# Hybrid short-convolution and RG-LRU block with gated merge and gated FFN

A Trainium2 kernel in Tile, and a series of changes to it. Each change is traced through the code, then its result is given.

The kernel keeps channels on the 128 partitions and the 1024 tokens on the free axis, so each projection is a set of 128x128 weight blocks multiplied by activation blocks, eight where 1024 channels go in. Every fp32 operand of a projection is split into a `hi` and a `lo` float32r part, and `mm_k` adds three products per block in PSUM, where four two-bank tiles rotate. A list `items` holds weight loads and their consumers in order; each iteration loads up to `AHEAD = 2` entries, through three `raw` slots and two slots each of `whi` and `wlo`. ScalarE does activations and the high split, VectorE most evacuations, most convolution taps and the recurrent scan, GpSimd some elementwise work and DMA. Dependencies between engines and the reuse of slots come from the recorded reads and writes of each tile: a slot is released only after its last reader.

## The reference

~~~python
import jax, jax.numpy as jnp
from jax import lax
import numpy as np
D_MODEL = 1024
BATCH = 1
SEQ = 1024
DEPTH = 1
CHUNK = 64
CONV_WIDTH = D_MODEL
CONV_GROUPS = 16
CONV_K = 3
LRU_WIDTH = D_MODEL
LRU_HEADS = 16
LRU_HEAD_DIM = LRU_WIDTH // LRU_HEADS
LRU_CONV_K = 4
LRU_C = 8.0
D_FF = ((-(-8 * D_MODEL // 3)) + 255) // 256 * 256
RMS_EPS = 1e-6
IN_WIDTHS = (CONV_WIDTH, CONV_WIDTH, CONV_WIDTH, LRU_WIDTH, LRU_WIDTH, D_MODEL, D_MODEL)
IN_TOTAL = sum(IN_WIDTHS)
SPLIT_POINTS = tuple(int(v) for v in np.cumsum(IN_WIDTHS)[:-1])
kernel_name = "hybrid_shortconv_rglru_gated_merge"
def rmsnorm(x, g):
    xf = x.astype(jnp.float32)
    var = jnp.mean(xf * xf, axis=-1, keepdims=True)
    return (xf * lax.rsqrt(var + RMS_EPS) * g.astype(jnp.float32)).astype(x.dtype)
def causal_depthwise_conv(x, w, b=None):
    K = w.shape[0]
    S = x.shape[1]
    xp = jnp.pad(x, ((0, 0), (K - 1, 0), (0, 0)))
    y = xp[:, 0:S] * w[0]
    for k in range(1, K):
        y = y + xp[:, k:k + S] * w[k]
    if b is not None:
        y = y + b
    return y
def rg_lru(x, w_a, b_a, w_x, b_x, lam):
    Bsz, S, W = x.shape
    f32 = jnp.float32
    xf = x.astype(f32)
    xh = xf.reshape(Bsz, S, LRU_HEADS, LRU_HEAD_DIM)
    r = jax.nn.sigmoid(jnp.einsum('bshd,hde->bshe', xh, w_a.astype(f32)).reshape(Bsz, S, W) + b_a.astype(f32))
    i = jax.nn.sigmoid(jnp.einsum('bshd,hde->bshe', xh, w_x.astype(f32)).reshape(Bsz, S, W) + b_x.astype(f32))
    log_a = -LRU_C * r * jax.nn.softplus(-lam.astype(f32))
    a = jnp.exp(log_a)
    b = jnp.sqrt(-jnp.expm1(2.0 * log_a)) * (i * xf)
    n_chunks = S // CHUNK
    a_c = a.reshape(Bsz, n_chunks, CHUNK, W)
    b_c = b.reshape(Bsz, n_chunks, CHUNK, W)
    def combine(left, right):
        a_l, b_l = left
        a_r, b_r = right
        return a_l * a_r, a_r * b_l + b_r
    a_cum, h_loc = lax.associative_scan(combine, (a_c, b_c), axis=2)
    def step(h_prev, inp):
        a_cum_k, h_loc_k = inp
        h = h_loc_k + a_cum_k * h_prev[:, None, :]
        return h[:, -1], h
    h0 = jnp.zeros((Bsz, W), f32)
    _, hs = lax.scan(step, h0, (jnp.moveaxis(a_cum, 1, 0), jnp.moveaxis(h_loc, 1, 0)))
    return jnp.moveaxis(hs, 0, 1).reshape(Bsz, S, W).astype(x.dtype)
def setup_inputs(seed: int = 0) -> dict:
    key = jax.random.key(seed)
    ks = jax.random.split(key, 24)
    f32 = jnp.float32
    nrm = lambda k, shape, fan_in: jax.random.normal(k, shape, f32) * (fan_in ** -0.5)
    x = jax.random.normal(ks[0], (BATCH, SEQ, D_MODEL), f32)
    ln1_g = 1.0 + 0.02 * jax.random.normal(ks[1], (DEPTH, D_MODEL), f32)
    w_in = nrm(ks[2], (DEPTH, D_MODEL, IN_TOTAL), D_MODEL)
    conv_a_w = nrm(ks[3], (DEPTH, CONV_K, CONV_WIDTH), CONV_K)
    conv_b_w = nrm(ks[4], (DEPTH, LRU_CONV_K, LRU_WIDTH), LRU_CONV_K)
    conv_b_b = 0.02 * jax.random.normal(ks[5], (DEPTH, LRU_WIDTH), f32)
    lru_wa = nrm(ks[6], (DEPTH, LRU_HEADS, LRU_HEAD_DIM, LRU_HEAD_DIM), LRU_HEAD_DIM)
    lru_ba = 0.02 * jax.random.normal(ks[7], (DEPTH, LRU_WIDTH), f32)
    lru_wx = nrm(ks[8], (DEPTH, LRU_HEADS, LRU_HEAD_DIM, LRU_HEAD_DIM), LRU_HEAD_DIM)
    lru_bx = 0.02 * jax.random.normal(ks[9], (DEPTH, LRU_WIDTH), f32)
    u = jax.random.uniform(ks[10], (DEPTH, LRU_WIDTH), f32, 0.9, 0.999)
    s = u ** (1.0 / LRU_C)
    lru_lambda = jnp.log(s) - jnp.log1p(-s)
    w_out_a = nrm(ks[11], (DEPTH, CONV_WIDTH, D_MODEL), CONV_WIDTH)
    w_out_b = nrm(ks[12], (DEPTH, LRU_WIDTH, D_MODEL), LRU_WIDTH)
    gate_bias = 0.02 * jax.random.normal(ks[13], (DEPTH, 2, D_MODEL), f32)
    w_o = nrm(ks[14], (DEPTH, D_MODEL, D_MODEL), D_MODEL)
    ln2_g = 1.0 + 0.02 * jax.random.normal(ks[15], (DEPTH, D_MODEL), f32)
    w_ffn_gate = nrm(ks[16], (DEPTH, D_MODEL, D_FF), D_MODEL)
    w_ffn_up = nrm(ks[17], (DEPTH, D_MODEL, D_FF), D_MODEL)
    w_ffn_down = nrm(ks[18], (DEPTH, D_FF, D_MODEL), D_FF)
    final_g = 1.0 + 0.02 * jax.random.normal(ks[19], (D_MODEL,), f32)
    return {"x": x, "ln1_g": ln1_g, "w_in": w_in, "conv_a_w": conv_a_w,
            "conv_b_w": conv_b_w, "conv_b_b": conv_b_b, "lru_wa": lru_wa,
            "lru_ba": lru_ba, "lru_wx": lru_wx, "lru_bx": lru_bx,
            "lru_lambda": lru_lambda, "w_out_a": w_out_a, "w_out_b": w_out_b,
            "gate_bias": gate_bias, "w_o": w_o, "ln2_g": ln2_g,
            "w_ffn_gate": w_ffn_gate, "w_ffn_up": w_ffn_up,
            "w_ffn_down": w_ffn_down, "final_g": final_g}
def reference(x, ln1_g, w_in, conv_a_w, conv_b_w, conv_b_b, lru_wa, lru_ba,
              lru_wx, lru_bx, lru_lambda, w_out_a, w_out_b, gate_bias, w_o,
              ln2_g, w_ffn_gate, w_ffn_up, w_ffn_down, final_g):
    for l in range(DEPTH):
        h = rmsnorm(x, ln1_g[l])
        proj = h @ w_in[l]
        b_a, c_a, x_a, x_b, g_b, gate_a_logit, gate_b_logit = jnp.split(proj, SPLIT_POINTS, axis=-1)
        y_a = b_a * causal_depthwise_conv(c_a * x_a, conv_a_w[l])
        u_b = causal_depthwise_conv(x_b, conv_b_w[l], conv_b_b[l])
        y_b = rg_lru(u_b, lru_wa[l], lru_ba[l], lru_wx[l], lru_bx[l], lru_lambda[l])
        y_b = y_b * jax.nn.gelu(g_b)
        merged = (jax.nn.sigmoid(gate_a_logit + gate_bias[l, 0]) * (y_a @ w_out_a[l])
                  + jax.nn.sigmoid(gate_b_logit + gate_bias[l, 1]) * (y_b @ w_out_b[l]))
        x = x + merged @ w_o[l]
        h = rmsnorm(x, ln2_g[l])
        x = x + (jax.nn.silu(h @ w_ffn_gate[l]) * (h @ w_ffn_up[l])) @ w_ffn_down[l]
    return rmsnorm(x, final_g)
_drawn_inputs = setup_inputs
def setup_inputs(seed=0):
    import zlib
    import numpy as np
    out = dict(_drawn_inputs(seed))
    spreads = {}
    factors = {'ln1_g': 2.743,
     'lru_ba': 59.662,
     'lru_bx': 54.703,
     'gate_bias': 8.0,
     'ln2_g': 12.072,
     'final_g': 8.047,
     'conv_b_b': 4.791}
    for name, (base, spread) in spreads.items():
        noise = np.random.default_rng([zlib.crc32(name.encode()), seed]).standard_normal(out[name].shape)
        drawn = base * np.exp(spread * noise) if base else spread * noise
        out[name] = __import__('jax').numpy.asarray(drawn.astype(out[name].dtype))
    for name, factor in factors.items():
        out[name] = (out[name] * factor).astype(out[name].dtype)
    return out
~~~

## The kernel

This version passes the check below.

~~~python
from contextlib import ExitStack
import concourse.bass as bass
import concourse.tile as tile
from concourse import mybir
from concourse._compat import with_exitstack
F32 = mybir.dt.float32
F32R = mybir.dt.float32r
AF = mybir.ActivationFunctionType
ALU = mybir.AluOpType
P = 128
T = 1024
D = 1024
KT = D // P
HN = 512
NFF = 22
EPS = 1e-6
GROUPS = (5, 5, 5, 4, 3)
PIECES = ((0, 512), (512, 256), (768, 256))
V_CA, V_CB, V_CBB, V_BA, V_BX, V_LAM = 0, 24, 56, 64, 72, 80
V_GA, V_GB, V_G1, V_G2, V_GF = 88, 96, 104, 112, 120
NV = 128
C_B, C_C, C_X, C_XB, C_G, C_GA, C_GB = 0, 8, 16, 24, 32, 40, 48
@with_exitstack
def trunk(ctx: ExitStack, tc: tile.TileContext, xT, w_in, w_first, w_oa, w_ob, w_o, w_g, w_u, w_d, lru, vec, out):
    nc = tc.nc
    cp = ctx.enter_context(tc.tile_pool(name="cp", bufs=1))
    pa = ctx.enter_context(tc.tile_pool(name="pa", bufs=32))
    pt = ctx.enter_context(tc.tile_pool(name="pt", bufs=11))
    pw = ctx.enter_context(tc.tile_pool(name="pw", bufs=2))
    dr = ctx.enter_context(tc.tile_pool(name="dr", bufs=1, space=bass.MemoryType.DRAM))
    pp = ctx.enter_context(tc.tile_pool(name="pp", bufs=4, space=bass.MemoryType.PSUM))
    cnt = [0]
    def nm(s):
        cnt[0] += 1
        return f"{s}{cnt[0]}"
    def at(s, dt=F32R):
        return pa.tile([P, T], dt, tag="a", name=nm(s))
    def tt(s, dt=F32):
        return pt.tile([P, T], dt, tag="t", name=nm(s))
    def ps():
        return pp.tile([P, T], F32, tag="ps", name=nm("ps"))
    sc = cp.tile([P, NV], F32, name="sc")
    nc.gpsimd.dma_start(sc, vec)
    ones = cp.tile([P, P], F32, name="ones")
    nc.vector.memset(ones, 1.0)
    epst = cp.tile([P, 1], F32, name="epst")
    nc.vector.memset(epst, EPS)
    def col(base, c):
        return sc[:, base + c : base + c + 1]
    def split(src, hi, lo):
        nc.scalar.activation(hi, src, AF.Copy)
        nc.vector.tensor_sub(lo, src, hi.bitcast(F32))
    def load_w(ap, n, dma=None):
        raw = pw.tile([P, n], F32, tag="raw", name=nm("raw"), bufs=3)
        hi = pw.tile([P, n], F32R, tag="whi", name=nm("whi"))
        lo = pw.tile([P, n], F32R, tag="wlo", name=nm("wlo"))
        nc.sync.dma_start(raw, ap)
        split(raw, hi, lo)
        return hi, lo
    def mm_k(pst, w, act, k, kw, start, stop, halves=(0, 1)):
        whi, wlo = w
        ahi, alo = act
        ws = slice(kw * P, (kw + 1) * P)
        for n, (l, r) in enumerate(((wlo, ahi), (whi, alo), (whi, ahi))):
            for h in halves:
                hs = slice(h * HN, (h + 1) * HN)
                nc.tensor.matmul(
                    pst[:, hs], lhsT=l[:, ws], rhs=r[:, hs],
                    start=start and n == 0, stop=stop and n == 2,
                )
    def mm(pst, w, acts):
        n = len(acts)
        for k in range(n):
            mm_k(pst, w, acts[k], k, k, k == 0, k == n - 1)
    def win(c):
        return w_in[c].rearrange("p k m -> p (k m)")
    def sum_sq(first, src, S, add):
        if first:
            nc.scalar.activation(S, src, AF.Square)
        else:
            q = tt("sq")
            nc.scalar.activation(q, src, AF.Square)
            add(S, S, q)
    def sum_all(parts, pst, n=T):
        for i, s in enumerate(parts):
            for h in range(0, n, HN):
                hs = slice(h, min(h + HN, n))
                nc.tensor.matmul(pst[:, hs], lhsT=ones, rhs=s[:, hs], start=i == 0, stop=i == len(parts) - 1)
    def rstd(pst, R, v, y, n=T):
        nc.scalar.activation(y, pst[:, :n], AF.Ln, scale=1.0 / D, bias=epst[:, 0:1])
        nc.scalar.activation(y, y, AF.Exp, scale=-0.5)
        nc.vector.tensor_scalar(v, pst[:, :n], 1.0 / D, EPS, op0=ALU.mult, op1=ALU.add)
        nc.vector.tensor_mul(v, v, y)
        nc.vector.scalar_tensor_tensor(v, v, -0.5, y, op0=ALU.mult, op1=ALU.mult)
        nc.vector.scalar_tensor_tensor(R, v, 1.5, y, op0=ALU.add, op1=ALU.mult)
    R = cp.tile([P, T], F32, name="R")
    FIRST = (C_XB + 0, C_G + 0, C_GA + 0)
    S = tt("S")
    h1 = []
    first_ps = [ps() for _ in FIRST]
    first_s = ps()
    def load_first(k):
        w = load_w(w_first[k], len(FIRST) * P)
        xt = tt("x")
        nc.sync.dma_start(xt, xT[k * P : (k + 1) * P, :])
        return w, xt
    pend = [load_first(0), load_first(1)]
    for k in range(KT):
        if k + 2 < KT:
            pend.append(load_first(k + 2))
        w, xt = pend.pop(0)
        hi, lo = at("h"), at("h")
        nc.scalar.activation(hi, xt, AF.Copy, scale=col(V_G1, k))
        nc.vector.scalar_tensor_tensor(lo, xt, col(V_G1, k), hi.bitcast(F32), op0=ALU.mult, op1=ALU.subtract)
        h1.append((hi, lo))
        sum_sq(k == 0, xt, S, nc.vector.tensor_add)
        if k == KT - 1:
            sum_all((S,), first_s)
            rstd(first_s, R, tt("v"), tt("y"))
        for n, p in enumerate(first_ps):
            mm_k(p, w, h1[k], k, n, k == 0, k == KT - 1)
    lam = sc[:, V_LAM : V_LAM + 8]
    sp = cp.tile([P, 8], F32, name="sp")
    e1 = cp.tile([P, 8], F32, name="e1")
    e2 = cp.tile([P, 8], F32, name="e2")
    e3 = cp.tile([P, 8], F32, name="e3")
    cpos = cp.tile([P, 8], F32, name="cpos")
    cneg = cp.tile([P, 8], F32, name="cneg")
    nc.scalar.activation(e1, lam, AF.Abs)
    nc.scalar.activation(e1, e1, AF.Exp, scale=-1.0)
    nc.gpsimd.tensor_scalar(e2, e1, 2.0, None, op0=ALU.add)
    nc.vector.reciprocal(e2, e2)
    nc.gpsimd.tensor_mul(e1, e1, e2)
    nc.gpsimd.tensor_mul(e2, e1, e1)
    nc.gpsimd.tensor_scalar(e3, e2, 2.0 / 17, 2.0 / 15, op0=ALU.mult, op1=ALU.add)
    for d in (13, 11, 9, 7, 5, 3, 1):
        nc.gpsimd.tensor_mul(e3, e3, e2)
        nc.gpsimd.tensor_scalar(e3, e3, 2.0 / d, None, op0=ALU.add)
    nc.gpsimd.tensor_mul(e3, e3, e1)
    nc.gpsimd.tensor_scalar(sp, lam, -1.0, 0.0, op0=ALU.mult, op1=ALU.max)
    nc.gpsimd.tensor_add(sp, sp, e3)
    nc.gpsimd.tensor_scalar(cpos, sp, 8.0, None, op0=ALU.mult)
    nc.gpsimd.tensor_scalar(cneg, sp, -8.0, None, op0=ALU.mult)
    def conv_taps(u, src, base, nk):
        for k in range(nk - 1):
            sh = nk - 1 - k
            nc.vector.scalar_tensor_tensor(
                u[:, sh:], src[:, : T - sh], base(k), u[:, sh:], op0=ALU.mult, op1=ALU.add
            )
    yB = [None] * KT
    us = [None] * KT
    gel = [None] * KT
    def ev_xb(c):
        def f(p):
            xb, u = tt("xb"), tt("u")
            nc.vector.tensor_mul(xb, p, R)
            nc.scalar.activation(u, xb, AF.Identity, scale=col(V_CB + 24, c), bias=col(V_CBB, c))
            conv_taps(u, xb, lambda k: col(V_CB + 8 * k, c), 4)
            uh, ul = at("uh"), at("ul")
            split(u, uh, ul)
            us[c] = (u, uh, ul)
        return f
    def ev_g(c):
        def f(p):
            g = tt("g")
            nc.vector.tensor_mul(g, p, R)
            nc.scalar.activation(g, g, AF.Gelu_apprx_tanh)
            gel[c] = g
            lru_tail(c)
        return f
    hs_ = [None] * KT
    def lru_core(c, pr, pi):
        u, uh, ul = us[c]
        r, i, a, w = tt("r"), tt("i"), tt("aa"), tt("w")
        nc.scalar.activation(r, pr, AF.Sigmoid, bias=col(V_BA, c))
        nc.scalar.activation(i, pi, AF.Sigmoid, bias=col(V_BX, c))
        nc.gpsimd.tensor_mul(i, i, u)
        nc.scalar.activation(a, r, AF.Exp, scale=cneg[:, c : c + 1])
        nc.scalar.activation(r, r, AF.Tanh, scale=cpos[:, c : c + 1])
        nc.scalar.activation(w, a, AF.Square)
        nc.vector.scalar_tensor_tensor(w, w, 1.0, r, op0=ALU.add, op1=ALU.mult)
        nc.scalar.activation(w, w, AF.Sqrt)
        nc.vector.tensor_mul(w, w, i)
        nc.vector.tensor_tensor_scan(r, a, w, 0.0, op0=ALU.mult, op1=ALU.add)
        hs_[c] = r
    def lru_tail(c):
        if hs_[c] is None or gel[c] is None:
            return
        g = gel[c]
        nc.vector.tensor_mul(g, hs_[c], g)
        hi, lo = at("yb"), at("yb")
        split(g, hi, lo)
        yB[c] = (hi, lo)
    def gates(c, w):
        _, uh, ul = us[c]
        pr, pi = ps(), ps()
        for g, pst in ((0, pr), (1, pi)):
            mm_k(pst, w, (uh, ul), 0, g, True, True)
        lru_core(c, pr, pi)
        lru_tail(c)
    items = []
    def proj(c, ev):
        def f(w):
            p = ps()
            mm(p, w, h1)
            ev(p)
        items.append((win(c), D, f))
    def gate_item(c):
        items.append((lru[c].rearrange("p g m -> p (g m)"), 2 * P, lambda w, c=c: gates(c, w)))
    dsa = [dr.tile([P, T], F32, name=f"dsa{c}") for c in range(KT)]
    dmb = [dr.tile([P, T], F32, name=f"dmb{c}") for c in range(KT)]
    sgB = [None] * KT
    def ev_gate(m, base, keep):
        def f(p):
            g = tt("sg")
            nc.vector.tensor_mul(g, p, R)
            nc.scalar.activation(g, g, AF.Sigmoid, bias=col(base, m))
            if keep:
                sgB[m] = g
            else:
                nc.gpsimd.dma_start(dsa[m], g)
        return f
    gate_item(0)
    for c in range(1, KT):
        proj(C_XB + c, ev_xb(c))
        proj(C_G + c, ev_g(c))
        if c < KT - 1:
            proj(C_GA + c, ev_gate(c, V_GA, False))
        gate_item(c)
    proj(C_GA + KT - 1, ev_gate(KT - 1, V_GA, False))
    def outb(m):
        def f(w):
            p = ps()
            mm(p, w, yB)
            g = sgB[m]
            nc.vector.tensor_mul(g, g, p)
            nc.gpsimd.dma_start(dmb[m], g)
        items.append((w_ob[m].rearrange("p k m -> p (k m)"), D, f))
    for m in range(KT):
        proj(C_GB + m, ev_gate(m, V_GB, True))
        outb(m)
    yA = [None] * KT
    cxs = [None] * KT
    rr = [None]
    def ev_c(c):
        def f(p):
            if rr[0] is None:
                rr[0] = tt("rr")
                nc.vector.tensor_mul(rr[0], R, R)
            t = tt("c")
            nc.vector.tensor_mul(t, p, rr[0])
            cxs[c] = t
        return f
    def ev_x(c):
        def f(p):
            t = cxs[c]
            nc.vector.tensor_mul(t, t, p)
            cv = tt("cv")
            nc.scalar.activation(cv, t, AF.Copy, scale=col(V_CA + 16, c))
            conv_taps(cv, t, lambda k: col(V_CA + 8 * k, c), 3)
            cxs[c] = cv
        return f
    def ev_b(c):
        def f(p):
            b = tt("b")
            nc.vector.tensor_mul(b, p, R)
            nc.vector.tensor_mul(b, b, cxs[c])
            hi, lo = at("ya"), at("ya")
            split(b, hi, lo)
            yA[c] = (hi, lo)
        return f
    for c in range(KT):
        proj(C_C + c, ev_c(c))
        proj(C_X + c, ev_x(c))
        proj(C_B + c, ev_b(c))
    mg = [None] * KT
    def outa(m):
        def f(w):
            s, b = tt("s"), tt("mb")
            nc.gpsimd.dma_start(s, dsa[m])
            nc.gpsimd.dma_start(b, dmb[m])
            p = ps()
            mm(p, w, yA)
            nc.vector.tensor_mul(s, s, p)
            nc.vector.tensor_add(s, s, b)
            hi, lo = at("mg"), at("mg")
            split(s, hi, lo)
            mg[m] = (hi, lo)
        items.append((w_oa[m].rearrange("p k m -> p (k m)"), D, f))
    for m in range(KT):
        outa(m)
    x2 = [None] * KT
    h2 = [None] * KT
    s2 = [None]
    def wo(m):
        def f(w):
            x = tt("x2")
            nc.gpsimd.dma_start(x, xT[m * P : (m + 1) * P, :])
            p = ps()
            mm(p, w, mg)
            nc.vector.tensor_add(x, x, p)
            x2[m] = x
            hi, lo = at("h2"), at("h2")
            nc.scalar.activation(hi, x, AF.Copy, scale=col(V_G2, m))
            nc.vector.scalar_tensor_tensor(lo, x, col(V_G2, m), hi.bitcast(F32), op0=ALU.mult, op1=ALU.subtract)
            h2[m] = (hi, lo)
            if m == 0:
                s2[0] = tt("S2")
            sum_sq(m == 0, x, s2[0], nc.gpsimd.tensor_add)
        items.append((w_o[m].rearrange("p k m -> p (k m)"), D, f))
    for m in range(KT):
        wo(m)
    mids = [None] * NFF
    gs = [None]
    def ff_g(j):
        def f(w):
            p = ps()
            mm(p, w, h2)
            if j == 0:
                q = ps()
                sum_all((s2[0],), q)
                rstd(q, R, tt("v"), tt("y"))
            g = tt("fg")
            nc.vector.tensor_mul(g, p, R)
            nc.scalar.activation(g, g, AF.Silu)
            gs[0] = g
        items.append((w_g[j].rearrange("p k m -> p (k m)"), D, f))
    def ff_u(j):
        def f(w):
            p = ps()
            mm(p, w, h2)
            g = gs[0]
            u = tt("fu")
            nc.vector.tensor_mul(u, p, R)
            nc.vector.tensor_mul(u, u, g)
            hi, lo = at("m"), at("m")
            split(u, hi, lo)
            mids[j] = (hi, lo)
        items.append((w_u[j].rearrange("p k m -> p (k m)"), D, f))
    def down(j0, n):
        for m in range(KT):
            def f(w, m=m):
                p = ps()
                mm(p, w, mids[j0 : j0 + n])
                nc.vector.tensor_add(x2[m], x2[m], p)
            items.append((w_d[m][:, j0 : j0 + n, :].rearrange("p k m -> p (k m)"), n * P, f))
    wl = []
    def load_last(j0, n):
        for m in range(0, KT, 2):
            raw = pw.tile([P, T], F32, tag="raw", name=nm("raw"), bufs=3)
            v = raw[:, : 2 * n * P]
            for i in range(2):
                nc.sync.dma_start(v[:, i * n * P : (i + 1) * n * P], w_d[m + i][:, j0 : j0 + n, :].rearrange("p k m -> p (k m)"))
            hi, lo = at("wh"), at("wl")
            split(v, hi[:, : 2 * n * P], lo[:, : 2 * n * P])
            for i in range(2):
                wl.append((hi[:, i * n * P : (i + 1) * n * P], lo[:, i * n * P : (i + 1) * n * P]))
    def finish(pend):
        o, n, xs, ss = pend
        q = ps()
        sum_all(ss, q, n)
        Rp, v, y = (at("r", F32)[:, :n] for _ in range(3))
        rstd(q[:, :n], Rp, v, y, n)
        for m in range(KT):
            if m == KT - 1:
                nc.vector.scalar_tensor_tensor(xs[m], xs[m], col(V_GF, m), Rp, op0=ALU.mult, op1=ALU.mult)
            elif m % 3 == 2:
                nc.gpsimd.tensor_mul(xs[m], xs[m], Rp)
            else:
                nc.vector.tensor_mul(xs[m], xs[m], Rp)
            nc.sync.dma_start(out[m * P : (m + 1) * P, o : o + n], xs[m])
    def down_last(j0, n):
        pend = None
        for pi, (o, c) in enumerate(PIECES):
            S3 = at("S3", F32)[:, :c]
            xs = []
            for m in range(KT):
                p = ps()
                for i in range(n):
                    whi, wlo = wl[m]
                    ahi, alo = mids[j0 + i]
                    for z, (l, r) in enumerate(((wlo, ahi), (whi, alo), (whi, ahi))):
                        nc.tensor.matmul(
                            p[:, :c], lhsT=l[:, i * P : (i + 1) * P], rhs=r[:, o : o + c],
                            start=i == 0 and z == 0, stop=i == n - 1 and z == 2,
                        )
                x = x2[m][:, o : o + c]
                nc.vector.tensor_add(x, x, p[:, :c])
                xs.append(x)
                if m == 0:
                    nc.scalar.activation(S3, x, AF.Square)
                else:
                    q = at("sq", F32)[:, :c]
                    nc.scalar.activation(q, x, AF.Square)
                    if m < KT - 1:
                        nc.gpsimd.tensor_add(S3, S3, q)
                if m < KT - 1:
                    nc.scalar.activation(x, x, AF.Copy, scale=col(V_GF, m))
                if m == 1 and pend is not None:
                    finish(pend)
                    pend = None
            pend = (o, c, xs, (S3, q))
        finish(pend)
    ends = []
    j0 = 0
    for n in GROUPS:
        ends.append((j0, n))
        j0 += n
    gi = 0
    for j in range(NFF):
        ff_g(j)
        ff_u(j)
        if gi < len(ends) - 1:
            b, n = ends[gi]
            if gi < len(ends) - 2 and j == b + n:
                down(b, n)
                gi += 1
    items.append((None, 0, lambda w: load_last(*ends[-1])))
    down(*ends[-2])
    AHEAD = 2
    loaded = {}
    def ensure(i):
        if i < len(items) and i not in loaded:
            loaded[i] = load_w(items[i][0], items[i][1]) if items[i][1] else None
    for p, ev in zip(first_ps, (ev_xb(0), ev_g(0), ev_gate(0, V_GA, False))):
        ev(p)
    for i in range(len(items)):
        for d in range(AHEAD):
            ensure(i + d)
        items[i][2](loaded.pop(i))
    down_last(*ends[-1])
def kernel(x, ln1_g, w_in, conv_a_w, conv_b_w, conv_b_b, lru_wa, lru_ba, lru_wx, lru_bx, lru_lambda,
           w_out_a, w_out_b, gate_bias, w_o, ln2_g, w_ffn_gate, w_ffn_up, w_ffn_down, final_g):
    import numpy as np
    import concourse.bacc as bacc
    from concourse.bass_utils import run_bass_kernel_spmd
    def cols(a):
        a = np.asarray(a)
        return a.reshape(-1, KT, P).transpose(2, 0, 1).reshape(P, -1)
    def chunks(w):
        w = np.asarray(w)
        k, n = w.shape
        return np.ascontiguousarray(w.reshape(k // P, P, n // P, P).transpose(2, 1, 0, 3))
    vec = np.concatenate(
        [cols(a) for a in (conv_a_w[0], conv_b_w[0], conv_b_b[0], lru_ba[0], lru_bx[0], lru_lambda[0],
                           gate_bias[0], ln1_g[0], ln2_g[0], final_g)], axis=1)
    wa, wx = np.asarray(lru_wa)[0], np.asarray(lru_wx)[0]
    wi = chunks(w_in[0])
    first = np.ascontiguousarray(wi[[24, 32, 40]].transpose(2, 1, 0, 3)).reshape(KT, P, 3 * P)
    lru = np.zeros((KT, P, 2, P), wa.dtype)
    for c in range(KT):
        for g, w in enumerate((wa, wx)):
            lru[c, :64, g, :64] = w[2 * c]
            lru[c, 64:, g, 64:] = w[2 * c + 1]
    arrays = {
        "xT": np.ascontiguousarray(np.asarray(x)[0].T),
        "w_in": wi,
        "w_first": first,
        "w_oa": chunks(w_out_a[0]),
        "w_ob": chunks(w_out_b[0]),
        "w_o": chunks(w_o[0]),
        "w_g": chunks(w_ffn_gate[0]),
        "w_u": chunks(w_ffn_up[0]),
        "w_d": chunks(w_ffn_down[0]),
        "lru": lru,
        "vec": np.ascontiguousarray(vec),
    }
    nc = bacc.Bacc("TRN2", target_bir_lowering=False, num_devices=1)
    args = [nc.dram_tensor(f"in_{n}", a.shape, mybir.dt.from_np(a.dtype), kind="ExternalInput").ap()
            for n, a in arrays.items()]
    o = nc.dram_tensor("out_0", (D, T), F32, kind="ExternalOutput").ap()
    with tile.TileContext(nc) as tc:
        trunk(tc, *args, o)
    r = run_bass_kernel_spmd(nc, [{f"in_{n}": a for n, a in arrays.items()}], core_ids=[0])
    return np.ascontiguousarray(r.results[0]["out_0"].T)[None]
~~~

## The check

Each version is built for the chip and then run in the instruction-level simulator with its race detector on. The run must end, and the outputs must be finite and agree with the reference within bounds. A version can fail by a data race (a PSUM bank conflict among them), a semaphore race, a deadlock, NaN or inf, wrong values, a read of memory that it has not written, or a refusal by the build. The simulator fills memory that was never written with NaN and refuses most reads of bytes that still belong to an earlier tile. Tile gives a tile its slot at its first write; tiles of one tag take their slots in the order in which the code first writes them, while other ready work may be reordered; a deadlock over slots is found when the kernel is built.

## Change 1, to the kernel above

~~~diff
--- before.py
+++ after.py
@@ -54,7 +54,7 @@
         raw = pw.tile([P, n], F32, tag="raw", name=nm("raw"), bufs=3)
         hi = pw.tile([P, n], F32R, tag="whi", name=nm("whi"))
         lo = pw.tile([P, n], F32R, tag="wlo", name=nm("wlo"))
-        nc.sync.dma_start(raw, ap)
+        (dma or nc.sync).dma_start(raw, ap)
         split(raw, hi, lo)
         return hi, lo
     def mm_k(pst, w, act, k, kw, start, stop, halves=(0, 1)):
@@ -94,31 +94,51 @@
         nc.vector.scalar_tensor_tensor(v, v, -0.5, y, op0=ALU.mult, op1=ALU.mult)
         nc.vector.scalar_tensor_tensor(R, v, 1.5, y, op0=ALU.add, op1=ALU.mult)
     R = cp.tile([P, T], F32, name="R")
+    FLAG = 2
     FIRST = (C_XB + 0, C_G + 0, C_GA + 0)
     S = tt("S")
     h1 = []
     first_ps = [ps() for _ in FIRST]
     first_s = ps()
+    for _ in range(8):
+        nc.tensor.matmul(first_s[:, :P], lhsT=ones, rhs=ones, start=True, stop=True)
+    xf, wf = [], []
     def load_first(k):
-        w = load_w(w_first[k], len(FIRST) * P)
         xt = tt("x")
-        nc.sync.dma_start(xt, xT[k * P : (k + 1) * P, :])
-        return w, xt
-    pend = [load_first(0), load_first(1)]
+        src = xT[k * P : (k + 1) * P, :]
+        if k == 0:
+            nc.sync.dma_start(xt[:, :HN], src[:, :HN])
+            wf.append(load_w(w_first[k], len(FIRST) * P, nc.scalar))
+            nc.sync.dma_start(xt[:, HN:], src[:, HN:])
+        else:
+            wf.append(load_w(w_first[k], len(FIRST) * P))
+            nc.sync.dma_start(xt, src)
+        xf.append(xt)
+    def first_mm(k):
+        for h in range(2):
+            for n, p in enumerate(first_ps):
+                mm_k(p, wf[k], h1[k], k, n, k == 0, k == KT - 1, (h,))
+    load_first(0)
+    load_first(1)
     for k in range(KT):
         if k + 2 < KT:
-            pend.append(load_first(k + 2))
-        w, xt = pend.pop(0)
+            load_first(k + 2)
+        xt = xf[k]
         hi, lo = at("h"), at("h")
-        nc.scalar.activation(hi, xt, AF.Copy, scale=col(V_G1, k))
-        nc.vector.scalar_tensor_tensor(lo, xt, col(V_G1, k), hi.bitcast(F32), op0=ALU.mult, op1=ALU.subtract)
+        for h in range(2 if k == 0 else 1):
+            hs = slice(h * HN, (h + 1) * HN) if k == 0 else slice(0, T)
+            nc.scalar.activation(hi[:, hs], xt[:, hs], AF.Copy, scale=col(V_G1, k))
+            nc.vector.scalar_tensor_tensor(
+                lo[:, hs], xt[:, hs], col(V_G1, k), hi[:, hs].bitcast(F32), op0=ALU.mult, op1=ALU.subtract
+            )
         h1.append((hi, lo))
         sum_sq(k == 0, xt, S, nc.vector.tensor_add)
-        if k == KT - 1:
-            sum_all((S,), first_s)
-            rstd(first_s, R, tt("v"), tt("y"))
-        for n, p in enumerate(first_ps):
-            mm_k(p, w, h1[k], k, n, k == 0, k == KT - 1)
+        if k >= FLAG:
+            first_mm(k - FLAG)
+    sum_all((S,), first_s)
+    rstd(first_s, R, tt("v"), tt("y"))
+    for k in range(KT - FLAG, KT):
+        first_mm(k)
     lam = sc[:, V_LAM : V_LAM + 8]
     sp = cp.tile([P, 8], F32, name="sp")
     e1 = cp.tile([P, 8], F32, name="e1")
@@ -220,13 +240,13 @@
             else:
                 nc.gpsimd.dma_start(dsa[m], g)
         return f
-    gate_item(0)
     for c in range(1, KT):
         proj(C_XB + c, ev_xb(c))
+        gate_item(c - 1)
         proj(C_G + c, ev_g(c))
         if c < KT - 1:
             proj(C_GA + c, ev_gate(c, V_GA, False))
-        gate_item(c)
+    gate_item(KT - 1)
     proj(C_GA + KT - 1, ev_gate(KT - 1, V_GA, False))
     def outb(m):
         def f(w):
@@ -396,7 +416,7 @@
                         nc.gpsimd.tensor_add(S3, S3, q)
                 if m < KT - 1:
                     nc.scalar.activation(x, x, AF.Copy, scale=col(V_GF, m))
-                if m == 1 and pend is not None:
+                if m == 3 and pend is not None:
                     finish(pend)
                     pend = None
             pend = (o, c, xs, (S3, q))
~~~

It delays the first projections' matmuls behind the loads through first_mm, adds warm-up matmuls into first_s, splits the first x load, and moves the gate items and finish later. Two things are to be checked: whether whi and wlo, with two slots each, free up without a cycle while wf[k] awaits first_mm(k), and whether sum_all's start=True leaves nothing of the warm-up products in first_s.

`load_first(2)` stands ahead of the `hi` of k = 0, and its `split` is the third write to `whi` and `wlo`, which have two slots. It needs the slots that `first_mm(0)` frees at k = 2. `first_mm(0)` needs `wf[0]` and `h1[0]`; the latter lies in tag "a", so it is ready work that passes the blocked write. In general the split of k + 2 waits for `first_mm(k)`, and `raw` k + 3, with three slots, waits for the split of k. Each of these waits reaches back to an `xT` load queued earlier, so no circle forms.

The eight warm-up matmuls write columns 0–127 of the first bank of `first_s`. `sum_all((S,), first_s)` then issues two matmuls of 512 columns, one per bank, both with `start=True`. By the PSUM page of the Trainium skill, such a matmul clears the bank's bits and overwrites, so all 1024 columns that `rstd` reads hold only the sums.

`gate_item(c - 1)` queues 0 to 6 and `gate_item(KT - 1)` queues 7, each once.

Verdict: it passes the check.

Result: the version passed the check.

## Change 2, on top of change 1

~~~diff
--- before.py
+++ after.py
@@ -14,7 +14,8 @@
 HN = 512
 NFF = 22
 EPS = 1e-6
-GROUPS = (5, 5, 5, 4, 3)
+GROUPS = (5, 5, 5, 3, 4)
+ON_POOL = (3, 6)
 PIECES = ((0, 512), (512, 256), (768, 256))
 V_CA, V_CB, V_CBB, V_BA, V_BX, V_LAM = 0, 24, 56, 64, 72, 80
 V_GA, V_GB, V_G1, V_G2, V_GF = 88, 96, 104, 112, 120
@@ -87,12 +88,12 @@
                 hs = slice(h, min(h + HN, n))
                 nc.tensor.matmul(pst[:, hs], lhsT=ones, rhs=s[:, hs], start=i == 0, stop=i == len(parts) - 1)
     def rstd(pst, R, v, y, n=T):
-        nc.scalar.activation(y, pst[:, :n], AF.Ln, scale=1.0 / D, bias=epst[:, 0:1])
-        nc.scalar.activation(y, y, AF.Exp, scale=-0.5)
+        nc.scalar.activation(y, pst[:, :n], AF.Abs_reciprocal_sqrt, scale=1.0 / D, bias=epst[:, 0:1])
         nc.vector.tensor_scalar(v, pst[:, :n], 1.0 / D, EPS, op0=ALU.mult, op1=ALU.add)
-        nc.vector.tensor_mul(v, v, y)
-        nc.vector.scalar_tensor_tensor(v, v, -0.5, y, op0=ALU.mult, op1=ALU.mult)
-        nc.vector.scalar_tensor_tensor(R, v, 1.5, y, op0=ALU.add, op1=ALU.mult)
+        for dst in (y, R):
+            nc.vector.tensor_mul(R, v, y)
+            nc.vector.scalar_tensor_tensor(R, R, -0.5, y, op0=ALU.mult, op1=ALU.mult)
+            nc.vector.scalar_tensor_tensor(dst, R, 1.5, y, op0=ALU.add, op1=ALU.mult)
     R = cp.tile([P, T], F32, name="R")
     FLAG = 2
     FIRST = (C_XB + 0, C_G + 0, C_GA + 0)
@@ -246,7 +247,7 @@
         proj(C_G + c, ev_g(c))
         if c < KT - 1:
             proj(C_GA + c, ev_gate(c, V_GA, False))
-    gate_item(KT - 1)
+        gate_item(c)
     proj(C_GA + KT - 1, ev_gate(KT - 1, V_GA, False))
     def outb(m):
         def f(w):
@@ -357,43 +358,52 @@
             split(u, hi, lo)
             mids[j] = (hi, lo)
         items.append((w_u[j].rearrange("p k m -> p (k m)"), D, f))
-    def down(j0, n):
+    def down(j0, n, also=None):
         for m in range(KT):
             def f(w, m=m):
                 p = ps()
                 mm(p, w, mids[j0 : j0 + n])
                 nc.vector.tensor_add(x2[m], x2[m], p)
+                if also:
+                    also(m)
             items.append((w_d[m][:, j0 : j0 + n, :].rearrange("p k m -> p (k m)"), n * P, f))
     wl = []
-    def load_last(j0, n):
-        for m in range(0, KT, 2):
-            raw = pw.tile([P, T], F32, tag="raw", name=nm("raw"), bufs=3)
-            v = raw[:, : 2 * n * P]
-            for i in range(2):
-                nc.sync.dma_start(v[:, i * n * P : (i + 1) * n * P], w_d[m + i][:, j0 : j0 + n, :].rearrange("p k m -> p (k m)"))
-            hi, lo = at("wh"), at("wl")
-            split(v, hi[:, : 2 * n * P], lo[:, : 2 * n * P])
-            for i in range(2):
-                wl.append((hi[:, i * n * P : (i + 1) * n * P], lo[:, i * n * P : (i + 1) * n * P]))
+    def load_last(m, j0, n):
+        raw = pw.tile([P, T], F32, tag="raw", name=nm("raw"), bufs=3)
+        v = raw[:, : 2 * n * P]
+        for i in range(2):
+            nc.sync.dma_start(v[:, i * n * P : (i + 1) * n * P], w_d[m + i][:, j0 : j0 + n, :].rearrange("p k m -> p (k m)"))
+        hi, lo = at("wh"), at("wl")
+        split(v, hi[:, : 2 * n * P], lo[:, : 2 * n * P])
+        for i in range(2):
+            wl.append((hi[:, i * n * P : (i + 1) * n * P], lo[:, i * n * P : (i + 1) * n * P]))
     def finish(pend):
         o, n, xs, ss = pend
         q = ps()
         sum_all(ss, q, n)
         Rp, v, y = (at("r", F32)[:, :n] for _ in range(3))
         rstd(q[:, :n], Rp, v, y, n)
-        for m in range(KT):
-            if m == KT - 1:
-                nc.vector.scalar_tensor_tensor(xs[m], xs[m], col(V_GF, m), Rp, op0=ALU.mult, op1=ALU.mult)
-            elif m % 3 == 2:
-                nc.gpsimd.tensor_mul(xs[m], xs[m], Rp)
-            else:
-                nc.vector.tensor_mul(xs[m], xs[m], Rp)
-            nc.sync.dma_start(out[m * P : (m + 1) * P, o : o + n], xs[m])
+        g = T // n
+        for m0 in range(0, KT, g):
+            ot = at("o", F32)
+            for i in range(g):
+                m = m0 + i
+                dst = ot[:, i * n : (i + 1) * n]
+                if m in ON_POOL:
+                    nc.gpsimd.tensor_mul(dst, xs[m], Rp)
+                else:
+                    nc.vector.scalar_tensor_tensor(dst, xs[m], col(V_GF, m), Rp, op0=ALU.mult, op1=ALU.mult)
+            dma = nc.sync if (m0 // g) % 2 == 0 else nc.scalar
+            dma.dma_start(
+                out[m0 * P : (m0 + g) * P, o : o + n].rearrange("(i p) t -> p i t", p=P),
+                ot.rearrange("p (i t) -> p i t", i=g),
+            )
     def down_last(j0, n):
         pend = None
-        for pi, (o, c) in enumerate(PIECES):
+        for o, c in PIECES:
             S3 = at("S3", F32)[:, :c]
             xs = []
+            ss = [S3]
             for m in range(KT):
                 p = ps()
                 for i in range(n):
@@ -412,14 +422,16 @@
                 else:
                     q = at("sq", F32)[:, :c]
                     nc.scalar.activation(q, x, AF.Square)
-                    if m < KT - 1:
+                    if m < KT - 2:
                         nc.gpsimd.tensor_add(S3, S3, q)
-                if m < KT - 1:
+                    else:
+                        ss.append(q)
+                if m in ON_POOL:
                     nc.scalar.activation(x, x, AF.Copy, scale=col(V_GF, m))
                 if m == 3 and pend is not None:
                     finish(pend)
                     pend = None
-            pend = (o, c, xs, (S3, q))
+            pend = (o, c, xs, ss)
         finish(pend)
     ends = []
     j0 = 0
@@ -435,13 +447,12 @@
             if gi < len(ends) - 2 and j == b + n:
                 down(b, n)
                 gi += 1
-    items.append((None, 0, lambda w: load_last(*ends[-1])))
-    down(*ends[-2])
+    down(*ends[-2], lambda m: load_last(m - 1, *ends[-1]) if m % 2 else None)
     AHEAD = 2
     loaded = {}
     def ensure(i):
         if i < len(items) and i not in loaded:
-            loaded[i] = load_w(items[i][0], items[i][1]) if items[i][1] else None
+            loaded[i] = load_w(items[i][0], items[i][1])
     for p, ev in zip(first_ps, (ev_xb(0), ev_g(0), ev_gate(0, V_GA, False))):
         ev(p)
     for i in range(len(items)):
~~~

It changes rstd to Abs_reciprocal_sqrt with two Newton steps, regroups the down projection, interleaves load_last with it, batches output stores through ot, and queues gate_item(c) inside the projection loop. Two things are to be checked: whether each c passes through gates and lru_tail once only, and whether each xs[m] receives col(V_GF, m) exactly once between down_last and finish.

In pass c the items are XB c, `gate_item(c - 1)`, G c, GA c while c < 7, and the new `gate_item(c)`. Passes 1 to 7 thus queue gates 0, 1, 1, 2, 2, 3 and so on to 6, 6, 7: blocks 1 to 6 twice. At the first `gates(c)`, `gel[c]` is already set, so `lru_tail` runs `nc.vector.tensor_mul(g, hs_[c], g)` into the tile of `gel[c]` itself. In pass c + 1 `lru_core` reads the unchanged `us[c]` and yields the same h, and `lru_tail` multiplies that tile once more. `yB[c]` is rebound to h squared times gelu for six of the eight blocks, and every `outb(m)` sums over all eight.

`ON_POOL` is `(3, 6)`. For those two, `down_last` applies `scale=col(V_GF, m)` and `finish` multiplies by `Rp` alone; for the other six, only the `scalar_tensor_tensor` in `finish` applies the column. Each row block gets it once, so this place holds. The output is wrong through the recurrent branch.

Verdict: it gives wrong values.

Result: the version gave wrong values.

~~~text
output 0 (1, 1024, 1024): relative error 9.384e-01 (under 2e-2 is asked for); farthest at (0, 999, 645): -18.312076568603516 for 24.516616821289062
~~~

## Change 3, on top of change 1

~~~diff
--- before.py
+++ after.py
@@ -14,7 +14,8 @@
 HN = 512
 NFF = 22
 EPS = 1e-6
-GROUPS = (5, 5, 5, 4, 3)
+GROUPS = (5, 5, 5, 3, 4)
+ON_POOL = (3, 6)
 PIECES = ((0, 512), (512, 256), (768, 256))
 V_CA, V_CB, V_CBB, V_BA, V_BX, V_LAM = 0, 24, 56, 64, 72, 80
 V_GA, V_GB, V_G1, V_G2, V_GF = 88, 96, 104, 112, 120
@@ -87,12 +88,12 @@
                 hs = slice(h, min(h + HN, n))
                 nc.tensor.matmul(pst[:, hs], lhsT=ones, rhs=s[:, hs], start=i == 0, stop=i == len(parts) - 1)
     def rstd(pst, R, v, y, n=T):
-        nc.scalar.activation(y, pst[:, :n], AF.Ln, scale=1.0 / D, bias=epst[:, 0:1])
-        nc.scalar.activation(y, y, AF.Exp, scale=-0.5)
+        nc.scalar.activation(y, pst[:, :n], AF.Abs_reciprocal_sqrt, scale=1.0 / D, bias=epst[:, 0:1])
         nc.vector.tensor_scalar(v, pst[:, :n], 1.0 / D, EPS, op0=ALU.mult, op1=ALU.add)
-        nc.vector.tensor_mul(v, v, y)
-        nc.vector.scalar_tensor_tensor(v, v, -0.5, y, op0=ALU.mult, op1=ALU.mult)
-        nc.vector.scalar_tensor_tensor(R, v, 1.5, y, op0=ALU.add, op1=ALU.mult)
+        for dst in (y, R):
+            nc.vector.tensor_mul(R, v, y)
+            nc.vector.scalar_tensor_tensor(R, R, -0.5, y, op0=ALU.mult, op1=ALU.mult)
+            nc.vector.scalar_tensor_tensor(dst, R, 1.5, y, op0=ALU.add, op1=ALU.mult)
     R = cp.tile([P, T], F32, name="R")
     FLAG = 2
     FIRST = (C_XB + 0, C_G + 0, C_GA + 0)
@@ -357,43 +358,52 @@
             split(u, hi, lo)
             mids[j] = (hi, lo)
         items.append((w_u[j].rearrange("p k m -> p (k m)"), D, f))
-    def down(j0, n):
+    def down(j0, n, also=None):
         for m in range(KT):
             def f(w, m=m):
                 p = ps()
                 mm(p, w, mids[j0 : j0 + n])
                 nc.vector.tensor_add(x2[m], x2[m], p)
+                if also:
+                    also(m)
             items.append((w_d[m][:, j0 : j0 + n, :].rearrange("p k m -> p (k m)"), n * P, f))
     wl = []
-    def load_last(j0, n):
-        for m in range(0, KT, 2):
-            raw = pw.tile([P, T], F32, tag="raw", name=nm("raw"), bufs=3)
-            v = raw[:, : 2 * n * P]
-            for i in range(2):
-                nc.sync.dma_start(v[:, i * n * P : (i + 1) * n * P], w_d[m + i][:, j0 : j0 + n, :].rearrange("p k m -> p (k m)"))
-            hi, lo = at("wh"), at("wl")
-            split(v, hi[:, : 2 * n * P], lo[:, : 2 * n * P])
-            for i in range(2):
-                wl.append((hi[:, i * n * P : (i + 1) * n * P], lo[:, i * n * P : (i + 1) * n * P]))
+    def load_last(m, j0, n):
+        raw = pw.tile([P, T], F32, tag="raw", name=nm("raw"), bufs=3)
+        v = raw[:, : 2 * n * P]
+        for i in range(2):
+            nc.sync.dma_start(v[:, i * n * P : (i + 1) * n * P], w_d[m + i][:, j0 : j0 + n, :].rearrange("p k m -> p (k m)"))
+        hi, lo = at("wh"), at("wl")
+        split(v, hi[:, : 2 * n * P], lo[:, : 2 * n * P])
+        for i in range(2):
+            wl.append((hi[:, i * n * P : (i + 1) * n * P], lo[:, i * n * P : (i + 1) * n * P]))
     def finish(pend):
         o, n, xs, ss = pend
         q = ps()
         sum_all(ss, q, n)
         Rp, v, y = (at("r", F32)[:, :n] for _ in range(3))
         rstd(q[:, :n], Rp, v, y, n)
-        for m in range(KT):
-            if m == KT - 1:
-                nc.vector.scalar_tensor_tensor(xs[m], xs[m], col(V_GF, m), Rp, op0=ALU.mult, op1=ALU.mult)
-            elif m % 3 == 2:
-                nc.gpsimd.tensor_mul(xs[m], xs[m], Rp)
-            else:
-                nc.vector.tensor_mul(xs[m], xs[m], Rp)
-            nc.sync.dma_start(out[m * P : (m + 1) * P, o : o + n], xs[m])
+        g = T // n
+        for m0 in range(0, KT, g):
+            ot = at("o", F32)
+            for i in range(g):
+                m = m0 + i
+                dst = ot[:, i * n : (i + 1) * n]
+                if m in ON_POOL:
+                    nc.gpsimd.tensor_mul(dst, xs[m], Rp)
+                else:
+                    nc.vector.scalar_tensor_tensor(dst, xs[m], col(V_GF, m), Rp, op0=ALU.mult, op1=ALU.mult)
+            dma = nc.sync if (m0 // g) % 2 == 0 else nc.scalar
+            dma.dma_start(
+                out[m0 * P : (m0 + g) * P, o : o + n].rearrange("(i p) t -> p i t", p=P),
+                ot.rearrange("p (i t) -> p i t", i=g),
+            )
     def down_last(j0, n):
         pend = None
-        for pi, (o, c) in enumerate(PIECES):
+        for o, c in PIECES:
             S3 = at("S3", F32)[:, :c]
             xs = []
+            ss = [S3]
             for m in range(KT):
                 p = ps()
                 for i in range(n):
@@ -412,14 +422,16 @@
                 else:
                     q = at("sq", F32)[:, :c]
                     nc.scalar.activation(q, x, AF.Square)
-                    if m < KT - 1:
+                    if m < KT - 2:
                         nc.gpsimd.tensor_add(S3, S3, q)
-                if m < KT - 1:
+                    else:
+                        ss.append(q)
+                if m in ON_POOL:
                     nc.scalar.activation(x, x, AF.Copy, scale=col(V_GF, m))
                 if m == 3 and pend is not None:
                     finish(pend)
                     pend = None
-            pend = (o, c, xs, (S3, q))
+            pend = (o, c, xs, ss)
         finish(pend)
     ends = []
     j0 = 0
@@ -435,13 +447,12 @@
             if gi < len(ends) - 2 and j == b + n:
                 down(b, n)
                 gi += 1
-    items.append((None, 0, lambda w: load_last(*ends[-1])))
-    down(*ends[-2])
+    down(*ends[-2], lambda m: load_last(m - 1, *ends[-1]) if m % 2 else None)
     AHEAD = 2
     loaded = {}
     def ensure(i):
         if i < len(items) and i not in loaded:
-            loaded[i] = load_w(items[i][0], items[i][1]) if items[i][1] else None
+            loaded[i] = load_w(items[i][0], items[i][1])
     for p, ev in zip(first_ps, (ev_xb(0), ev_g(0), ev_gate(0, V_GA, False))):
         ev(p)
     for i in range(len(items)):
~~~

It changes rstd to Abs_reciprocal_sqrt with two Newton steps, regroups the down projection, interleaves load_last with it, and batches output stores through ot. Two things are to be checked: whether the wh and wl tiles find slots of tag "a" while mids and h2 are still held, and whether each xs[m] receives col(V_GF, m) exactly once between down_last and finish.

`GROUPS` sums to 22 with the last two groups at j = 15 to 17 and 18 to 21. At `ff_u(21)` tag "a" holds 16 tiles of `h2` and 14 of `mids[15]` to `mids[21]`, 30 of 32. The items of `down(*ends[-2], ...)` come after it, when the matmuls of `ff_u(21)` have been the last readers of `h2`, so 14 remain. The odd m call `load_last` with 0, 2, 4 and 6, two tiles each: at most 22 held. `wl` is appended in the order of m, and `2 * n * P` is 1024, the whole `raw` tile.

`ON_POOL` is `(3, 6)`. For these, `down_last` scales `x` by `col(V_GF, m)` and `finish` multiplies by `Rp` only. For 0, 1, 2, 4, 5 and 7 the column enters only in the `scalar_tensor_tensor` of `finish`. Each block is scaled once.

`AF.Square` reads `x` before that scaling. `S3` takes m = 0 to 5 and `ss` adds the `q` of 6 and 7, so all eight squares enter `sum_all`.

Verdict: it passes the check.

Result: the version passed the check.

## Change 4, on top of change 1

~~~diff
--- before.py
+++ after.py
@@ -54,7 +54,7 @@
         raw = pw.tile([P, n], F32, tag="raw", name=nm("raw"), bufs=3)
         hi = pw.tile([P, n], F32R, tag="whi", name=nm("whi"))
         lo = pw.tile([P, n], F32R, tag="wlo", name=nm("wlo"))
-        (dma or nc.sync).dma_start(raw, ap)
+        nc.sync.dma_start(raw, ap)
         split(raw, hi, lo)
         return hi, lo
     def mm_k(pst, w, act, k, kw, start, stop, halves=(0, 1)):
@@ -87,12 +87,12 @@
                 hs = slice(h, min(h + HN, n))
                 nc.tensor.matmul(pst[:, hs], lhsT=ones, rhs=s[:, hs], start=i == 0, stop=i == len(parts) - 1)
     def rstd(pst, R, v, y, n=T):
-        nc.scalar.activation(y, pst[:, :n], AF.Ln, scale=1.0 / D, bias=epst[:, 0:1])
-        nc.scalar.activation(y, y, AF.Exp, scale=-0.5)
+        nc.scalar.activation(y, pst[:, :n], AF.Abs_reciprocal_sqrt, scale=1.0 / D, bias=epst[:, 0:1])
         nc.vector.tensor_scalar(v, pst[:, :n], 1.0 / D, EPS, op0=ALU.mult, op1=ALU.add)
-        nc.vector.tensor_mul(v, v, y)
-        nc.vector.scalar_tensor_tensor(v, v, -0.5, y, op0=ALU.mult, op1=ALU.mult)
-        nc.vector.scalar_tensor_tensor(R, v, 1.5, y, op0=ALU.add, op1=ALU.mult)
+        for dst in (y, R):
+            nc.vector.tensor_mul(R, v, y)
+            nc.vector.scalar_tensor_tensor(R, R, -0.5, y, op0=ALU.mult, op1=ALU.mult)
+            nc.vector.scalar_tensor_tensor(dst, R, 1.5, y, op0=ALU.add, op1=ALU.mult)
     R = cp.tile([P, T], F32, name="R")
     FLAG = 2
     FIRST = (C_XB + 0, C_G + 0, C_GA + 0)
@@ -240,13 +240,13 @@
             else:
                 nc.gpsimd.dma_start(dsa[m], g)
         return f
+    gate_item(0)
     for c in range(1, KT):
         proj(C_XB + c, ev_xb(c))
-        gate_item(c - 1)
         proj(C_G + c, ev_g(c))
         if c < KT - 1:
             proj(C_GA + c, ev_gate(c, V_GA, False))
-    gate_item(KT - 1)
+        gate_item(c)
     proj(C_GA + KT - 1, ev_gate(KT - 1, V_GA, False))
     def outb(m):
         def f(w):
@@ -416,7 +416,7 @@
                         nc.gpsimd.tensor_add(S3, S3, q)
                 if m < KT - 1:
                     nc.scalar.activation(x, x, AF.Copy, scale=col(V_GF, m))
-                if m == 3 and pend is not None:
+                if m == 1 and pend is not None:
                     finish(pend)
                     pend = None
             pend = (o, c, xs, (S3, q))
~~~

It changes rstd to Abs_reciprocal_sqrt with two Newton steps that use R as scratch, sends every load_w transfer through nc.sync, and restores the earlier gate order and finish point. Two things are to be checked: whether v and y still hold the values each Newton step needs when R is overwritten, and whether us[c] is set before each gates(c) reads it.

`nc.vector.tensor_scalar(v, ...)` writes mean plus eps once, and no line of the loop writes `v`. In the trip with `dst` = `y`, `R` becomes v·y, then −0.5·v·y², and the last line writes (R + 1.5)·y into `y`. The trip with `dst` = `R` starts with `nc.vector.tensor_mul(R, v, y)` from the refined `y`, so nothing old in `R` is read. `R`, `v` and `y` are separate tiles at each call, the three `at("r", F32)` of `finish` included. Earlier readers of the shared `R` are recorded before the write in `ff_g(0)`, which waits for them.

`ev_xb(0)` runs in the `zip` loop ahead of all items and sets `us[0]`, so `gate_item(0)` finds it. For c = 1 to 7, `proj(C_XB + c, ev_xb(c))` stands before `gate_item(c)` in the same pass. Gates 0 to 7 are queued once each, so each `gel[c]` is multiplied once.

The weight transfer of `load_first(0)` goes to `nc.sync`, where its `raw` slot is the first of three and empty.

Verdict: it passes the check.

Result: the version passed the check.

## Change 5, on top of change 3

~~~diff
--- before.py
+++ after.py
@@ -88,58 +88,38 @@
                 hs = slice(h, min(h + HN, n))
                 nc.tensor.matmul(pst[:, hs], lhsT=ones, rhs=s[:, hs], start=i == 0, stop=i == len(parts) - 1)
     def rstd(pst, R, v, y, n=T):
-        nc.scalar.activation(y, pst[:, :n], AF.Abs_reciprocal_sqrt, scale=1.0 / D, bias=epst[:, 0:1])
+        nc.scalar.activation(y, pst[:, :n], AF.Ln, scale=1.0 / D, bias=epst[:, 0:1])
+        nc.scalar.activation(y, y, AF.Exp, scale=-0.5)
         nc.vector.tensor_scalar(v, pst[:, :n], 1.0 / D, EPS, op0=ALU.mult, op1=ALU.add)
-        for dst in (y, R):
-            nc.vector.tensor_mul(R, v, y)
-            nc.vector.scalar_tensor_tensor(R, R, -0.5, y, op0=ALU.mult, op1=ALU.mult)
-            nc.vector.scalar_tensor_tensor(dst, R, 1.5, y, op0=ALU.add, op1=ALU.mult)
+        nc.vector.tensor_mul(v, v, y)
+        nc.vector.scalar_tensor_tensor(v, v, -0.5, y, op0=ALU.mult, op1=ALU.mult)
+        nc.vector.scalar_tensor_tensor(R, v, 1.5, y, op0=ALU.add, op1=ALU.mult)
     R = cp.tile([P, T], F32, name="R")
-    FLAG = 2
     FIRST = (C_XB + 0, C_G + 0, C_GA + 0)
     S = tt("S")
     h1 = []
     first_ps = [ps() for _ in FIRST]
     first_s = ps()
-    for _ in range(8):
-        nc.tensor.matmul(first_s[:, :P], lhsT=ones, rhs=ones, start=True, stop=True)
-    xf, wf = [], []
     def load_first(k):
+        w = load_w(w_first[k], len(FIRST) * P)
         xt = tt("x")
-        src = xT[k * P : (k + 1) * P, :]
-        if k == 0:
-            nc.sync.dma_start(xt[:, :HN], src[:, :HN])
-            wf.append(load_w(w_first[k], len(FIRST) * P, nc.scalar))
-            nc.sync.dma_start(xt[:, HN:], src[:, HN:])
-        else:
-            wf.append(load_w(w_first[k], len(FIRST) * P))
-            nc.sync.dma_start(xt, src)
-        xf.append(xt)
-    def first_mm(k):
-        for h in range(2):
-            for n, p in enumerate(first_ps):
-                mm_k(p, wf[k], h1[k], k, n, k == 0, k == KT - 1, (h,))
-    load_first(0)
-    load_first(1)
+        nc.sync.dma_start(xt, xT[k * P : (k + 1) * P, :])
+        return w, xt
+    pend = [load_first(0), load_first(1)]
     for k in range(KT):
         if k + 2 < KT:
-            load_first(k + 2)
-        xt = xf[k]
+            pend.append(load_first(k + 2))
+        w, xt = pend.pop(0)
         hi, lo = at("h"), at("h")
-        for h in range(2 if k == 0 else 1):
-            hs = slice(h * HN, (h + 1) * HN) if k == 0 else slice(0, T)
-            nc.scalar.activation(hi[:, hs], xt[:, hs], AF.Copy, scale=col(V_G1, k))
-            nc.vector.scalar_tensor_tensor(
-                lo[:, hs], xt[:, hs], col(V_G1, k), hi[:, hs].bitcast(F32), op0=ALU.mult, op1=ALU.subtract
-            )
+        nc.scalar.activation(hi, xt, AF.Copy, scale=col(V_G1, k))
+        nc.vector.scalar_tensor_tensor(lo, xt, col(V_G1, k), hi.bitcast(F32), op0=ALU.mult, op1=ALU.subtract)
         h1.append((hi, lo))
         sum_sq(k == 0, xt, S, nc.vector.tensor_add)
-        if k >= FLAG:
-            first_mm(k - FLAG)
-    sum_all((S,), first_s)
-    rstd(first_s, R, tt("v"), tt("y"))
-    for k in range(KT - FLAG, KT):
-        first_mm(k)
+        if k == KT - 1:
+            sum_all((S,), first_s)
+            rstd(first_s, R, tt("v"), tt("y"))
+        for n, p in enumerate(first_ps):
+            mm_k(p, w, h1[k], k, n, k == 0, k == KT - 1)
     lam = sc[:, V_LAM : V_LAM + 8]
     sp = cp.tile([P, 8], F32, name="sp")
     e1 = cp.tile([P, 8], F32, name="e1")
~~~

It restores the Ln and Exp form of rstd with one Newton step and the earlier first phase, in which each k's matmuls stand in iteration k, after its hi and lo. Two things are to be checked: whether v, overwritten in place, yields the right reciprocal root in R for every caller, and whether load_first(k + 2) can obtain its whi and wlo slots without blocking the matmuls that free them.

`y` receives exp(−0.5·ln(mean + eps)) and `v` receives mean + eps. The three following lines make `v` into v·y, then −0.5·v·y², and write (v + 1.5)·y to `R`: one Newton step. Only those lines read the overwritten `v`, and `R` is never an input. The first phase and `ff_g(0)` pass fresh `tt("v")` and `tt("y")`; `finish` passes three separate `at("r", F32)` tiles cut to n columns. `R`, `v` and `y` are distinct for every caller.

`load_first(2)` precedes the matmuls of k = 0, and its `split` needs the `whi` and `wlo` slots that these matmuls release. They need `h1[0]`, whose tiles lie in tag "a" and depend only on `xt` of k = 0 and on `sc`. That work is ready and passes the blocked split. The split of k + 2 waits on the matmuls of k, and `raw` k + 3 waits on the split of k, whose own slots come from the matmuls of k − 2. Their `xT` load is queued earlier on `nc.sync`, so the chain ends. Every use of `FLAG`, `xf` and `wf` lies in the removed lines.

Verdict: it passes the check.

Result: the version passed the check.

## Change 6, on top of change 3

~~~diff
--- before.py
+++ after.py
@@ -422,16 +422,14 @@
                 else:
                     q = at("sq", F32)[:, :c]
                     nc.scalar.activation(q, x, AF.Square)
-                    if m < KT - 2:
+                    if m < KT - 1:
                         nc.gpsimd.tensor_add(S3, S3, q)
-                    else:
-                        ss.append(q)
-                if m in ON_POOL:
+                if m < KT - 1:
                     nc.scalar.activation(x, x, AF.Copy, scale=col(V_GF, m))
-                if m == 3 and pend is not None:
+                if m == 1 and pend is not None:
                     finish(pend)
                     pend = None
-            pend = (o, c, xs, ss)
+            pend = (o, c, xs, (S3, q))
         finish(pend)
     ends = []
     j0 = 0
~~~

It makes down_last fold all but the last square into S3, scale every x but the last by V_GF, and call finish at m == 1. Two things are to be checked: whether the pair (S3, q) counts each of the eight squares exactly once, and whether each output row is multiplied by col(V_GF, m) exactly once across down_last and finish.

`AF.Square` of m = 0 writes `S3`. With `if m < KT - 1`, the squares of m = 1 to 6 are added to it, and the `q` of m = 7 stays apart. `(S3, q)` therefore holds seven plus one, all eight squares, and each is taken before the in-place scaling of `x`. Calling `finish` at m == 1 reads the finished tiles of the preceding piece. This place holds.

`nc.scalar.activation(x, x, AF.Copy, scale=col(V_GF, m))` now runs for m = 0 to 6, and `x` is the same slice that `xs[m]` names. `finish` still tests `if m in ON_POOL` with `ON_POOL = (3, 6)`. Blocks 3 and 6 are multiplied there by `Rp` alone, and block 7 gets its column only there: one factor each.

For m = 0, 1, 2, 4 and 5 the `scalar_tensor_tensor` applies `col(V_GF, m)` to a value that already carries it. Five blocks, 640 of 1024 channels, leave with the gain squared. The inputs scale `final_g` by 8.047, so those channels are about eight times too large.

Verdict: it gives wrong values.

Result: the version gave wrong values.

~~~text
output 0 (1, 1024, 1024): relative error 5.572e+00 (under 2e-2 is asked for); farthest at (0, 777, 542): 317.91961669921875 for 38.005897521972656
~~~

## Change 7, to the kernel above

~~~diff
--- before.py
+++ after.py
@@ -54,7 +54,7 @@
         raw = pw.tile([P, n], F32, tag="raw", name=nm("raw"), bufs=3)
         hi = pw.tile([P, n], F32R, tag="whi", name=nm("whi"))
         lo = pw.tile([P, n], F32R, tag="wlo", name=nm("wlo"))
-        nc.sync.dma_start(raw, ap)
+        (dma or nc.sync).dma_start(raw, ap)
         split(raw, hi, lo)
         return hi, lo
     def mm_k(pst, w, act, k, kw, start, stop, halves=(0, 1)):
@@ -94,6 +94,7 @@
         nc.vector.scalar_tensor_tensor(v, v, -0.5, y, op0=ALU.mult, op1=ALU.mult)
         nc.vector.scalar_tensor_tensor(R, v, 1.5, y, op0=ALU.add, op1=ALU.mult)
     R = cp.tile([P, T], F32, name="R")
+    FLAG = 2
     FIRST = (C_XB + 0, C_G + 0, C_GA + 0)
     S = tt("S")
     h1 = []
@@ -220,13 +221,13 @@
             else:
                 nc.gpsimd.dma_start(dsa[m], g)
         return f
-    gate_item(0)
     for c in range(1, KT):
         proj(C_XB + c, ev_xb(c))
+        gate_item(c - 1)
         proj(C_G + c, ev_g(c))
         if c < KT - 1:
             proj(C_GA + c, ev_gate(c, V_GA, False))
-        gate_item(c)
+    gate_item(KT - 1)
     proj(C_GA + KT - 1, ev_gate(KT - 1, V_GA, False))
     def outb(m):
         def f(w):
@@ -396,7 +397,7 @@
                         nc.gpsimd.tensor_add(S3, S3, q)
                 if m < KT - 1:
                     nc.scalar.activation(x, x, AF.Copy, scale=col(V_GF, m))
-                if m == 1 and pend is not None:
+                if m == 3 and pend is not None:
                     finish(pend)
                     pend = None
             pend = (o, c, xs, (S3, q))
~~~

It lets load_w take another DMA queue, adds an unused FLAG, queues gate items 0 to 6 each after the next XB projection, and calls finish at m == 3. Two things are to be checked: whether every us[c] and gel[c] is ready and every yB[c] set under the new gate order, and whether the tiles in pend keep their contents until the later finish reads them.

`ev_xb(0)` and `ev_g(0)` run before the item loop, and `gate_item(c - 1)` for c = 1 to 7 queues gates 0 to 6 a pass after their XB and G projections. `gate_item(KT - 1)` follows the pass that sets `us[7]` and `gel[7]`. Each `ev_g(c)` finds `hs_[c]` None, so `lru_tail` acts once, in `gates(c)`, and all eight `yB[c]` exist before `outb(0)`. In pass 7 tag "a" holds 16 tiles of `h1`, 12 of `yB[0]` to `yB[5]` and 4 of `us[6]` and `us[7]`: 32 of 32. The gate matmuls release two before the next `yb` pair is written.

`S3` and `q` of `pend` lie in tag "a" and are released only after `sum_all` in `finish` reads them. With these 2, 6 tiles of `mids` and 8 of `wl` held, 16 slots remain for the next piece. The `xs` slices cover columns 0–511, 512–767 and 768–1023, which are disjoint, so a later piece does not touch them.

No call passes `dma`, so the loads of `load_w` stay on `nc.sync`.

Verdict: it passes the check.

Result: the version passed the check.
